# A change to a kernel

A Trainium2 kernel in Tile. Each change is traced through the code before it is run; then its result is given, and at the end why.

## The inputs

From the reference program:

~~~python
D_MODEL = 2048
BATCH = 1
SEQ = 256
DEPTH = 1
DEC_BATCH = 8
DEC_SEQ = 16
PAST_LEN = 128
CHUNK = 64
D_POOL = D_MODEL
POOL_WINDOWS = (2, 4, 8, 16)
N_POOL_GROUPS = len(POOL_WINDOWS)
POOL_GROUP = D_POOL // N_POOL_GROUPS
POOL_KEEP = max(POOL_WINDOWS) - 1
D_INNER = 2 * D_MODEL
SSD_HEAD_DIM = 64
SSD_HEADS = D_INNER // SSD_HEAD_DIM
SSD_GROUPS = 8
HEADS_PER_GROUP = SSD_HEADS // SSD_GROUPS
D_STATE = 128
CONV_W = 4
D_CONV = D_INNER + 2 * SSD_GROUPS * D_STATE
SSD_CHUNK = CHUNK
NORM_GROUP = D_INNER // SSD_GROUPS
D_FF = 4 * D_MODEL
N_BRANCH = 2
OFF_POOL = 0
OFF_Z = OFF_POOL + D_POOL
OFF_XBC = OFF_Z + D_INNER
OFF_DT = OFF_XBC + D_CONV
OFF_GATE = OFF_DT + SSD_HEADS
IN_COLS = OFF_GATE + N_BRANCH * D_MODEL
EPS = 1e-6
kernel_name = 'hybrid_pool_ssd_stream_step'
_drawn_inputs = setup_inputs
def setup_inputs(seed: int = 0) -> dict:
    key = jax.random.key(seed)
    ks = jax.random.split(key, 24)
    f32 = jnp.float32
    nrm = lambda k, shape, s: jax.random.normal(k, shape, f32) * s
    dt0 = jnp.exp(jax.random.uniform(ks[9], (DEPTH, SSD_HEADS), f32, math.log(1e-3), math.log(1e-1)))
    return {
        'x_prompt': nrm(ks[0], (BATCH, SEQ, D_MODEL), 1.0),
        'x_sample': nrm(ks[1], (DEC_BATCH, DEC_SEQ, D_MODEL), 1.0),
        'state_pool': nrm(ks[2], (DEPTH, DEC_BATCH, POOL_KEEP, D_POOL), 1.0),
        'state_conv': nrm(ks[3], (DEPTH, DEC_BATCH, CONV_W - 1, D_CONV), 1.0),
        'state_ssm': nrm(ks[4], (DEPTH, DEC_BATCH, SSD_HEADS, SSD_HEAD_DIM, D_STATE), 0.1),
        'w_in': nrm(ks[5], (DEPTH, D_MODEL, IN_COLS), D_MODEL ** -0.5),
        'pool_w': nrm(ks[6], (DEPTH, N_POOL_GROUPS, POOL_GROUP, POOL_GROUP), POOL_GROUP ** -0.5),
        'pool_scale': 1.0 + nrm(ks[7], (DEPTH, D_POOL), 0.1),
        'conv_w': nrm(ks[8], (DEPTH, CONV_W, D_CONV), CONV_W ** -0.5),
        'conv_b': nrm(ks[10], (DEPTH, D_CONV), 0.01),
        'dt_bias': dt0 + jnp.log(-jnp.expm1(-dt0)),
        'a_log': jnp.log(jax.random.uniform(ks[11], (DEPTH, SSD_HEADS), f32, 1.0, 16.0)),
        'd_skip': 1.0 + nrm(ks[12], (DEPTH, SSD_HEADS), 0.1),
        'ssd_norm': 1.0 + nrm(ks[13], (DEPTH, D_INNER), 0.1),
        'w_pool_proj': nrm(ks[14], (DEPTH, D_POOL, D_MODEL), D_POOL ** -0.5),
        'w_ssd_proj': nrm(ks[15], (DEPTH, D_INNER, D_MODEL), D_INNER ** -0.5),
        'w_out': nrm(ks[16], (DEPTH, D_MODEL, D_MODEL), D_MODEL ** -0.5),
        'g_mix_pre': 1.0 + nrm(ks[17], (DEPTH, D_MODEL), 0.1),
        'g_mix_post': 1.0 + nrm(ks[18], (DEPTH, D_MODEL), 0.1),
        'w_up': nrm(ks[19], (DEPTH, D_MODEL, D_FF), D_MODEL ** -0.5),
        'w_down': nrm(ks[20], (DEPTH, D_FF, D_MODEL), D_FF ** -0.5),
        'g_mlp_pre': 1.0 + nrm(ks[21], (DEPTH, D_MODEL), 0.1),
        'g_mlp_post': 1.0 + nrm(ks[22], (DEPTH, D_MODEL), 0.1),
    }
def setup_inputs(seed=0):
    import zlib
    import numpy as np
    out = dict(_drawn_inputs(seed))
    spreads = {}
    factors = {'conv_b': 3.425}
    for name, (base, spread) in spreads.items():
        noise = np.random.default_rng([zlib.crc32(name.encode()), seed]).standard_normal(out[name].shape)
        drawn = base * np.exp(spread * noise) if base else spread * noise
        out[name] = __import__('jax').numpy.asarray(drawn.astype(out[name].dtype))
    for name, factor in factors.items():
        out[name] = (out[name] * factor).astype(out[name].dtype)
    return out
~~~

## The kernel

This version passes the check below. Parts that the changes do not touch are left out, as marked.

~~~python
from contextlib import ExitStack, nullcontext
import concourse.bass as bass
import concourse.tile as tile
from concourse import mybir
F32 = mybir.dt.float32
F32R = mybir.dt.float32r
I32 = mybir.dt.int32
AF = mybir.ActivationFunctionType
ALU = mybir.AluOpType
PSUM = bass.MemoryType.PSUM
DRAM = bass.MemoryType.DRAM
P = 128
T = 384
TP = 256
NB = 8
# ... lines 16 to 19 left out
NH = 64
# ... lines 21 to 26 left out
V_GPRE, V_GMLP, V_PSC, V_CW, V_CB, V_NRM, V_DSK, V_DTB, V_ALOG, V_END = 0, 16, 32, 48, 240, 288, 320, 352, 353, 384
def build(ctx, tc, io):
    nc = tc.nc
    v, s, te, gp, sy = nc.vector, nc.scalar, nc.tensor, nc.gpsimd, nc.sync
    consts = ctx.enter_context(tc.tile_pool(name="consts", bufs=1))
    wpool = ctx.enter_context(tc.tile_pool(name="wpool", bufs=3))
    psum = {}
    def banks(**kinds):
        psum.pop("stack", ExitStack()).close()
        psum["stack"] = ExitStack()
        for kind, n in kinds.items():
            name = f"ps_{kind}{psum.setdefault('turn', 0)}"
            psum[kind] = psum["stack"].enter_context(tc.tile_pool(name=name, bufs=n, space=PSUM, reuse_waits="tile"))
        psum["turn"] += 1
    ctx.callback(lambda: psum["stack"].close())
    banks(mm=4, ss=4)
    dram = ctx.enter_context(tc.tile_pool(name="dram", bufs=1, space=DRAM))
    cst = consts.tile([P, 352], F32, name="cst")
    rt = consts.tile([P, 128], F32, name="rt")
    vec = consts.tile([P, V_END], F32, name="vec")
# ... lines 47 to 52 left out
    def bank(kind, name):
        return psum[kind].tile([P, 512], F32, tag=kind, name=name)
    hold = [None, None]
    def behind(ins):
        return nullcontext() if ins is None else tc.issue_after(ins.ins)
    def wfetch(src, name):
        w = wpool.tile([P, 1024], F32, tag="w", name=f"w_{name}")
        sy.dma_start(w, src)
        return w, name
    def wsplit(f):
# ... lines 63 to 65 left out
        with behind(hold[0]):
            s.activation(h, w, AF.Copy)
        with behind(hold[1]):
            v.tensor_tensor(l, w, h.bitcast(F32), ALU.subtract)
        return h, l
    def wload(src, name):
        return wsplit(wfetch(src, name))
    def mm3(out, wh, wl, xh, xl, first, last):
        te.matmul(out, wh, xh, start=first, stop=False)
        te.matmul(out, wh, xl, start=False, stop=False)
        return te.matmul(out, wl, xh, start=False, stop=last)
    def half(o, q, wl_, rhs):
        h, l = wl_
        for k in range(8):
            i = q * 8 + k
            c = slice(k * P, k * P + P)
# ... lines 82 to 84 left out
    def proj(units, rhs, name):
        o = mmtile(f"pj_{name}")[:, :T]
        for q, src in enumerate(units):
            half(o, q, ready.pop(f"{name}_{q}", None) or wload(src, f"{name}_{q}"), rhs)
        return o
    def newton(pool, ms, shape, name):
# ... lines 91 to 93 left out
        for c in (3.0, 12.0, 768.0):
# ... lines 95 to 99 left out
            v.scalar_tensor_tensor(out=y, in0=a, scalar=c, in1=y, op0=ALU.subtract, op1=ALU.mult)
        v.tensor_scalar(y, y, -1.0 / 8192.0, None, ALU.mult)
        return y
    def rms_bc(pool, sumsq, n, name, after=None, keep=None):
        st = sstile(f"st_{name}")
        for b in range(3):
            te.matmul(st[:, b * 2 : b * 2 + 2], sumsq[:, b * P : b * P + P], ones[:, :2], start=True, stop=True)
        ms = pool.tile([P, 3], F32, tag="ms", name=f"ms_{name}")
        v.tensor_scalar(ms, st[:, 0:6:2], 1.0 / n, EPS, ALU.mult, ALU.add)
        y = newton(pool, ms, [P, 3], name)
        if keep is not None:
# ... lines 111 to 115 left out
        with behind(after):
# ... lines 117 to 119 left out
    chunk = lambda nm: [[dram.tile([P, 512], F32, name=f"{nm}_scr{i}_{b}") for b in range(3)] for i in range(4)]
    pp_scr, ma_scr, gb_scr = chunk("pp"), chunk("ma"), chunk("gb")
# ... lines 122 to 125 left out
    dec_scr = dram.tile([NH, NB], F32, name="dec_scr")
    turn = [0]
    DEPTH = 4
    spare, rawp = [None], [None]
    def split4(w, name):
# ... lines 131 to 135 left out
        s.activation(h, w, AF.Copy)
        v.tensor_tensor(l, w, h.bitcast(F32), ALU.subtract)
        return h, l
    def run(items, far=8):
        units = [x for x in items if isinstance(x, tuple)]
        n = len(units)
        got, hl = [None] * n, [None] * n
        def fetch(i):
            if i < n and units[i][0]:
                got[i] = units[i][0]()
        def prep(i):
            if i < n:
                hl[i] = units[i][1](got[i])
        def begin():
            for i in range(far):
                fetch(i)
            for i in range(DEPTH):
                prep(i)
        def rest():
            i = -1
            for x in items:
                if not isinstance(x, tuple):
                    x()
                    continue
                i += 1
                _, _, mm, post, soon = x
                if mm is None:
                    continue
                fetch(i + far)
                mm(hl[i])
                if soon:
                    post()
                prep(i + DEPTH)
                if not soon:
                    post()
                hl[i] = got[i] = None
        return begin, rest
    nothing = lambda *_: None
    def token_sums(t8, sf, sh, sl, k, wait=False):
        a11, a12 = t8[:, k, :P], t8[:, 4 + k.start : 4 + k.stop, :P]
        a21, a22 = t8[:, k, P:TP], t8[:, 4 + k.start : 4 + k.stop, P:TP]
        f = [sf[:, i, :, :] for i in range(4)]
        v.tensor_tensor(f[0], a22, a21, ALU.subtract)
        v.tensor_tensor(f[3], a11, a12, ALU.subtract)
# ... lines 180 to 192 stand in the diff
        srcs = dict(zip(NAMES, src))
        def add(d, n):
            v.tensor_tensor(raw[d], raw[d], raw[n], ALU.add)
        steps = [
            ("11", True, [(0, at(0, 0)), (7, at(0, 2))], nothing),
            ("12", True, [(8, at(0, 2))], lambda: add("11", "12")),
            ("21", True, [(1, at(4, 0)), (7, at(4, 2))], nothing),
            ("22", True, [(2, sm(3)), (8, at(4, 2))], lambda: add("12", "22")),
            ("11", False, [(4, sm(0))], lambda: add("22", "11")),
            ("12", False, [(6, sm(2))], lambda: add("21", "22")),
            ("22", False, [(5, sm(1))], nothing),
            ("21", False, [(3, at(4, 1))], nothing),
        ]
        begins, ends = {7: 0, 8: 1}, {7: 2, 8: 3}
        out = []
        for j, (kd, load, uses, then) in enumerate(steps):
# ... lines 209 to 215 stand in the diff
                def prep(_, j=j, q=q, kd=kd, hc=hc, then=then):
                    hl = split4(raw[kd][:, hc], f"{nm}_{j}_{q}")
                    if q:
                        then()
                    return hl
                def mm(hl, j=j, q=q, uses=uses, outs=outs):
                    if j == 0 and q == 0:
                        t2.extend(bank(tbank, f"t2_{nm}_{i}") for i in range(2))
                    if q == 0:
                        outs += [t2[r - 7] if r >= 7 else mmtile(f"wd{nm}_{r}") for r, _ in uses]
                    wh, wl = hl
                    for k2 in range(2):
                        k = q * 2 + k2
                        c = slice(k2 * 512, k2 * 512 + 512)
                        for (r, a), o in zip(uses, outs):
                            ah, al = a(k)
                            first = k == 0 and (r < 7 or begins[r] == j)
                            fin = k == 3 and (r < 7 or ends[r] == j)
                            te.matmul(o, ah, wh[:, c], start=first, stop=False)
                            te.matmul(o, ah, wl[:, c], start=False, stop=False)
                            te.matmul(o, al, wh[:, c], start=False, stop=fin)
                def post(j=j, q=q, uses=uses, outs=outs):
                    if q == 0:
                        return
                    for (r, _), o in zip(uses, outs):
                        if r < 7 or ends[r] == j:
                            evict(r, o)
                    extra(j)
                out.append((fetch if load else None, prep, mm, post, False))
        return out
    def outward(pool, tag="ev", bufs=3):
        def go(dst, o, first, name):
            e = pool.tile([P, 512], F32, tag=tag, name=f"ev_{name}", bufs=bufs)
            s.copy(e, o)
            if first:
                gp.dma_start(dst, e)
            else:
                gp.dma_start(dst, e, accum_op=ALU.add)
        return go
    def plain_unit(src, name, lhs, o, opened, first, fin, then):
        def mm(hl):
            if opened is not None:
                o.extend(opened())
            wh, wl = hl
            for k2 in range(2):
                c = slice(k2 * 512, k2 * 512 + 512)
                for b in range(3):
                    ah, al = lhs(k2, b)
                    te.matmul(o[b], ah, wh[:, c], start=first and k2 == 0, stop=False)
                    te.matmul(o[b], ah, wl[:, c], start=False, stop=False)
                    te.matmul(o[b], al, wh[:, c], start=False, stop=fin and k2 == 1)
        return (lambda: wfetch(src, name), lambda w: split4(*w), mm, then, False)
    def moving(o, units, lhs, tail, done):
        nk = len(lhs)
        def mm(b, wh, wl, k, k2):
            t = slice(b * P, b * P + P)
            c = slice(k2 * 512, k2 * 512 + 512)
# ... lines 273 to 276 left out
        n = len(units)
        for kp in range(n - tail):
            wh, wl = wload(*units[kp])
            for k2 in range(2):
                for b in range(3):
                    mm(b, wh, wl, kp * 2 + k2, k2)
        w = [wload(*units[kp]) for kp in range(n - tail, n)]
        for b in range(3):
            for i, (wh, wl) in enumerate(w):
                for k2 in range(2):
                    mm(b, wh, wl, (n - tail + i) * 2 + k2, k2)
            done(b)
    win = io["w_in"]
    def in_units(i):
        return [win[i, 0], win[i, 1]]
    main = ExitStack()
    small = main.enter_context(tc.tile_pool(name="small", bufs=1, side="right"))
    xgp = main.enter_context(tc.tile_pool(name="xgp", bufs=1, side="right"))
# ... lines 295 to 297 left out
    pha = ExitStack()
    pa = pha.enter_context(tc.tile_pool(name="pha", bufs=2, reuse_waits="tile"))
    def xload(lo, hi):
        for k in range(lo, hi):
            x = pa.tile([P, T], F32, name=f"x{k}", bufs=1)
            sy.dma_start(x, io["xT"][k])
            xr.append(x)
    def xsplit(lo, hi):
        for k in range(lo, hi):
# ... lines 307 to 309 left out
            g1 = vec[:, V_GPRE + k : V_GPRE + k + 1]
            s.activation(h, x, AF.Copy, scale=g1)
            v.scalar_tensor_tensor(out=l, in0=x, scalar=g1, in1=h.bitcast(F32), op0=ALU.mult, op1=ALU.subtract)
            xg.append((h, l))
    gp.dma_start(vec, io["vec"])
    warm = pa.tile([P, 512], mybir.dt.bfloat16, name="warm", bufs=1)
    gp.memset(warm, 0.0)
    wt = mmtile("warm_o")
    for _ in range(NWARM):
# ... lines 319 to 322 left out
    for c in (slice(0, 512), slice(512, 1024)):
        sy.dma_start(w[:, c], win[1, 0][:, c])
        xload(len(xr), len(xr) + 4)
        s.activation(h[:, c], w[:, c], AF.Copy)
        v.tensor_tensor(l[:, c], w[:, c], h[:, c].bitcast(F32), ALU.subtract)
    w0 = h, l
# ... lines 329 to 337 left out
    half(ps, 0, w0, xg)
# ... lines 339 to 346 left out
    sy.dma_start(cst[:, :C_MASK], io["cst"][:, :C_MASK])
    sy.dma_start(cst2, io["cst"][:, C_MASK:])
# ... lines 349 to 357 left out
    s.copy(rstd, rms_bc(pa, acc, DM, "x", keep=rt[:, :3]))
    pha.close()
    def dt_phase(pb):
        ps = proj(in_units(0), xg, "dt")
        n64 = lambda nm: pb.tile([NH, T], F32, name=nm)
        dtb = vec[:NH, V_DTB : V_DTB + 1]
        alog = vec[:NH, V_ALOG : V_ALOG + 1]
        nA = pb.tile([NH, 1], F32, name="nA")
        s.activation(nA, alog, AF.Exp)
        raw, ab, e, t1, t2, q = (n64(x) for x in ("raw", "ab", "e", "t1", "t2", "q"))
        v.tensor_tensor(raw, ps[:NH], rstd[:NH], ALU.mult)
        s.activation(ab, raw, AF.Abs, bias=dtb)
        s.activation(e, ab, AF.Exp, scale=-1.0)
# ... lines 371 to 378 left out
        v.tensor_scalar(raw, raw, dtb, 0.0, ALU.add, ALU.max)
        dt, cum = n64("dt"), n64("cum")
        v.scalar_tensor_tensor(out=dt, in0=q, scalar=2.0, in1=raw, op0=ALU.mult, op1=ALU.add)
        dta, we, dtw = n64("dta"), n64("we"), n64("dtw")
        v.tensor_scalar(dta, dt, nA, -1.0, ALU.mult, ALU.mult)
        v.tensor_tensor_scan(cum, cst2[:NH, C_SCAN - C_MASK : C_SCAN - C_MASK + T], dta, 0.0, ALU.mult, ALU.add)
        sy.dma_start(cum_scr, cum)
        nb = n64("nb")
        tot = pb.tile([NH, 1], F32, name="tot")
        v.tensor_tensor(tot, cum[:, 127:128], cum[:, 255:256], ALU.add)
        v.tensor_scalar(nb[:, :P], cum[:, :P], cum[:, 127:128], -1.0, ALU.subtract, ALU.mult)
        v.tensor_scalar(we[:, :P], cum[:, :P], tot, -1.0, ALU.subtract, ALU.mult)
        v.tensor_scalar(we[:, P:TP], cum[:, P:TP], cum[:, 255:256], -1.0, ALU.subtract, ALU.mult)
        cs = cum[:, TP:].rearrange("h (b t) -> h b t", b=NB)
        last = cs[:, :, TS_ - 1 : TS_]
        v.tensor_tensor(
            we[:, TP:].rearrange("h (b t) -> h b t", b=NB), last.to_broadcast([NH, NB, TS_]), cs, ALU.subtract
        )
        s.activation(we, we, AF.Exp)
        v.tensor_tensor(dtw, dt, we, ALU.mult)
        s.activation(nb[:, TP:], cum[:, TP:], AF.Exp)
        dec = pb.tile([NH, NB], F32, name="dec")
        s.activation(dec, last.squeeze(2), AF.Exp)
        sy.dma_start(dec_scr, dec)
        sy.dma_start(decb, dec_scr.partition_broadcast(P))
        srcs = [cum[:, i * P : i * P + P] for i in range(3)] + [dt[:, i * P : i * P + P] for i in range(3)]
        srcs += [dtw[:, i * P : i * P + P] for i in range(3)] + [nb[:, :P], nb[:, TP:]]
        for r in range(2):
            part = srcs[r * 8 : r * 8 + 8]
            o = sstile(f"tk{r}")
            for i, a in enumerate(part):
                te.transpose(o[:, i * NH : i * NH + NH], a, ident[:NH, :NH])
            v.tensor_copy(
                tok[:, r * 8 : r * 8 + len(part), :].rearrange("p a h -> p (a h)"), o[:, : len(part) * NH]
            )
# ... lines 414 to 420 stand in the diff
    temp = {}
    tstack = ExitStack()
    pc1 = tstack.enter_context(tc.tile_pool(name="phc", bufs=1, reuse_waits="tile"))
    pc2 = tstack.enter_context(tc.tile_pool(name="phc2", bufs=2, reuse_waits="tile"))
    pbufs = []
    for i in range(2):
# ... lines 427 to 465 stand in the diff
        bf = pbufs[k % 2]
        pv = bf[:, 15:271]
        sv = bf[:, 271:].rearrange("p (b t) -> p b t", b=NB)
        made = []
        def scaled():
            v.tensor_tensor(pv, ps[:, :TP], rstd[:, :TP], ALU.mult)
            v.tensor_tensor(
                sv[:, :, 15:],
                ps[:, TP:].rearrange("p (b t) -> p b t", b=NB),
                rstd[:, TP:].rearrange("p (b t) -> p b t", b=NB),
                ALU.mult,
            )
        def windows():
            stg = pc2.tile([P, 9, 15], F32, tag="stg", name=f"pstg{k}")
            s.copy(stg[:, 0, :], bf[:, 256:271])
            s.copy(stg[:, 1:, :], sv[:, :, 16:])
            gp.dma_start(io["new_pool"][k], stg)
            cur, sh = bf, 1
            while sh < w:
                nx = pc2.tile([P, 519], F32, tag="win", name=f"win{k}_{sh}")
                lo = 2 * sh - 1
                v.tensor_tensor(nx[:, lo:], cur[:, lo:], cur[:, lo - sh : 519 - sh], ALU.add)
                cur, sh = nx, sh * 2
            d = pc2.tile([P, T], F32, tag="d", name=f"d{k}")
            made.append(d)
            v.scalar_tensor_tensor(
                out=d[:, :TP], in0=cur[:, 15:271], scalar=1.0 / w, in1=pv, op0=ALU.mult, op1=ALU.subtract
            )
            v.scalar_tensor_tensor(
                out=d[:, TP:].rearrange("p (b t) -> p b t", b=NB),
                in0=cur[:, 271:].rearrange("p (b t) -> p b t", b=NB)[:, :, 15:],
                scalar=1.0 / w,
                in1=sv[:, :, 15:],
                op0=ALU.mult,
                op1=ALU.subtract,
            )
            rc = cst2[:, C_RC - C_MASK + gi * 16 : C_RC - C_MASK + gi * 16 + 16]
            v.tensor_tensor(d[:, :16], cur[:, 15:31], rc, ALU.mult)
            v.tensor_tensor(d[:, :16], d[:, :16], pv[:, :16], ALU.subtract)
        def high():
            h = m1.tile([P, T], F32R, tag=f"dh{k4}", name=f"dh{k}", bufs=1)
            l = m1.tile([P, T], F32R, tag=f"dl{k4}", name=f"dl{k}", bufs=1)
            s.activation(h, made[0], AF.Copy)
            dd[gi][k4] = (h, l)
        def low():
            h, l = dd[gi][k4]
            v.tensor_tensor(l, made[0], h.bitcast(F32), ALU.subtract)
        return scaled, windows, high, low
    def map_mm(gi, hf, h, l):
        outs = []
        for n2 in range(2):
            o = bank("pl" if "pl" in psum else "mm", f"pw{gi * 4 + hf * 2 + n2}")[:, :T]
            for k in range(4):
                c = slice((n2 * 4 + k) * P, (n2 * 4 + k + 1) * P)
                mm3(o, h[:, c], l[:, c], dd[gi][k][0], dd[gi][k][1], k == 0, k == 3)
            outs.append(o)
        return outs
    def map_post(gi, hf, outs):
        for n2, o in enumerate(outs):
            n = gi * 4 + hf * 2 + n2
            ah = m1.tile([P, T], F32R, tag=f"ah{n % 8}", name=f"ah{n}")
            al = m1.tile([P, T], F32R, tag=f"al{n % 8}", name=f"al{n}")
            sc = vec[:, V_PSC + n : V_PSC + n + 1]
            s.activation(ah, o, AF.Copy, scale=sc)
            v.scalar_tensor_tensor(out=al, in0=o, scalar=sc, in1=ah.bitcast(F32), op0=ALU.mult, op1=ALU.subtract)
            A[n] = (ah, al)
    def pool_units(k):
        ps, stages = [], []
        out = []
        for q in range(2):
            def mm(hl, q=q):
                if q == 0:
                    ps.append(mmtile(f"pj_p{k}")[:, :T])
                    stages.extend(pool_post(k, ps[0]))
                half(ps[0], q, hl, xg)
            out.append((lambda q=q: wfetch(win[1 + k, q], f"p{k}_{q}"), lambda w: split4(*w), mm, nothing, False))
        return out + [lambda i=i: stages[i]() for i in range(4)]
    def map_units(gi):
        out = []
        for hf in range(2):
            outs = []
            def mm(hl, hf=hf, outs=outs):
                outs += map_mm(gi, hf, *hl)
            def post(hf=hf, outs=outs):
# ... lines 550 to 623 stand in the diff
        def keep(w, name=name):
            ready[name] = wsplit(w)
        units.append((lambda src=src, name=name: wfetch(src, name), keep, None, None, False))
    begin, rest = run(units)
    begin()
# ... lines 629 to 635 stand in the diff
    late = main.enter_context(tc.tile_pool(name="late", bufs=1, side="right"))
    tok = late.tile([P, 11, NH], F32, name="tok")
    decb = late.tile([P, NH, NB], F32, name="decb")
    with tc.tile_pool(name="phdt", bufs=1, reuse_waits="tile") as pdt:
        dt_phase(pdt)
    with tc.tile_pool(name="phd", bufs=2, reuse_waits="tile") as pd, tc.tile_pool(
        name="phd1", bufs=1, reuse_waits="tile"
    ) as pd1:
        bst = []
        for i in range(2):
            b = pd1.tile([P, 4, 2, P], F32R, name=f"bst{i}")
            gp.memset(b.bitcast(F32), 0.0)
            bst.append(b)
        cst_ = pd1.tile([P, 48, 9, 3], F32, name="cstate")
        gp.dma_start(cst_, io["state_conv"])
        cbuf = []
        for i in range(3):
            b = pd1.tile([P, 24, 19], F32, name=f"cbuf{i}")
            gp.memset(b[:, 0, :3], 0.0)
            cbuf.append(b)
        seg = lambda a: a.rearrange("p (b t) -> p b t", b=24)
        ncv = [0]
        def conv(ui, c, tag, nb):
            ps = proj(in_units(ui), xg, f"x{c}")
            b = cbuf[ncv[0] % 3]
            ncv[0] += 1
            v.tensor_tensor(b[:, :, 3:], seg(ps), seg(rstd), ALU.mult)
            s.copy(b[:, 16:, :3], cst_[:, c, 1:])
            s.copy(b[:, 1:16, :3], b[:, 0:15, 16:])
            s.copy(cst_[:, c], b[:, 15:, 16:])
            a = pd.tile([P, T], F32, tag="cacc", name=f"cacc{c}")
            w = lambda j: vec[:, V_CW + c * 4 + j : V_CW + c * 4 + j + 1]
# ... lines 668 to 673 left out
            s.activation(o, a, AF.Silu, bias=vec[:, V_CB + c : V_CB + c + 1])
            return o
        for g in range(G):
# ... lines 677 to 680 left out
            for j in range(4):
                xs.append(conv(u0 + 2 + j, g * 4 + j, "xs", 6))
# ... lines 683 to 685 left out
            for j in range(4):
# ... lines 687 to 690 left out
                zs.append(z)
# ... lines 692 to 695 left out
            s.copy(Bk.rearrange("p b n -> p (b n)"), tr[:, :TP])
            Bhl = pd.tile([P, 2, P], F32R, tag="Bhl", name=f"Bhl{g}", bufs=1)
            s.activation(Bhl[:, 0, :], tr[:, TP:T], AF.Copy)
            v.tensor_tensor(Bhl[:, 1, :], tr[:, TP:T], Bhl[:, 0, :].bitcast(F32), ALU.subtract)
            bscr = b_scr[g]
            sy.dma_start(bscr, Bhl.bitcast(F32))
            bs = bst[g % 2]
            for p4 in range(4):
                for h2 in range(2):
                    sy.dma_start(
# ... lines 706 to 709 left out
            v.tensor_tensor(
                Cm,
                CT[:, TP:].unsqueeze(1).to_broadcast([P, 2, P]),
# ... lines 713 to 716 left out
            for sb, t0, c0, n in ((0, 0, 0, 256), (1, P, 256, P), (2, TP, T, P)):
# ... lines 718 to 723 left out
            for j in range(4):
                nm = f"{g}_{j}"
                h0 = g * 8 + j * 2
                j2 = j % 2
                if j2 == 0:
                    hs = pd.tile([P, NB, 2 * P], F32, tag="hs", name=f"hs{nm}")
                    sy.dma_start(hs, io["ssm"][g * 2 + j // 2])
                    xhl = pd.tile([P, 2, 2, P], F32R, tag="xhl", name=f"xhl{nm}", bufs=1)
                cbc = pd.tile([P, 2, T], F32, tag="cbc", name=f"cbc{nm}")
                sy.dma_start(cbc, cum_scr[h0 : h0 + 2, :].partition_broadcast(P))
                tr = sstile(f"trx{nm}")
# ... lines 735 to 737 left out
                xdt = pd.tile([P, 3, P], F32, tag="xdt", name=f"xdt{nm}")
                xdw = pd.tile([P, 3, P], F32, tag="xdw", name=f"xdw{nm}")
                for o, i in ((xdt, 3), (xdw, 6)):
                    v.tensor_tensor(
                        o.rearrange("p b (h q) -> p b h q", h=2),
                        tv,
                        tok[:, i : i + 3, h0 : h0 + 2].unsqueeze(3).to_broadcast([P, 3, 2, 64]),
                        ALU.mult,
                    )
                s.activation(xhl[:, 0, j2, :], xdw[:, 2, :], AF.Copy)
                v.tensor_tensor(xhl[:, 1, j2, :], xdw[:, 2, :], xhl[:, 0, j2, :].bitcast(F32), ALU.subtract)
                E = pd.tile([P, 2, 512], F32, tag="E", name=f"E{nm}")
                for hh in range(2):
                    s.activation(
                        E[:, hh, P:TP], cbc[:, hh, P:TP], AF.Exp, bias=tok[:, 9, h0 + hh : h0 + hh + 1]
                    )
                    for b, e0 in enumerate((0, TP, T)):
                        v.tensor_scalar(
                            E[:, hh, e0 : e0 + P],
                            cbc[:, hh, b * P : b * P + P],
                            tok[:, b, h0 + hh : h0 + hh + 1],
                            0.0,
                            ALU.subtract,
# ... lines 761 to 763 left out
                s.activation(E[:, :, TP:], E[:, :, TP:], AF.Exp)
                v.tensor_tensor(E, E, cbm.unsqueeze(1).to_broadcast([P, 2, 512]), ALU.mult)
                yi = sstile(f"yi{nm}")
# ... lines 767 to 775 left out
                yis = pd.tile([P, P], F32, tag="yis", name=f"yis{nm}")
                v.tensor_tensor(
                    yis.rearrange("p (h q) -> p h q", h=2),
                    yi[:, :P].rearrange("p (h q) -> p h q", h=2),
                    tok[:, 10, h0 : h0 + 2].unsqueeze(2).to_broadcast([P, 2, 64]),
                    ALU.mult,
                )
                Y = sstile(f"Y{nm}")
                for sb, e0, c0, n in ((0, 0, 0, TP), (1, TP, P, P), (2, T, TP, P)):
# ... lines 785 to 793 left out
                te.matmul(Y[:, TP:T], yis, ident, start=False, stop=True, skip_group_check=True)
                x = xs[j]
                v.scalar_tensor_tensor(
                    out=x,
                    in0=x,
                    scalar=vec[:, V_DSK + g * 4 + j : V_DSK + g * 4 + j + 1],
# ... lines 800 to 806 left out
                else:
                    q = pd.tile([P, T], F32, tag="ysq", name=f"ysq{nm}", bufs=1)
                    s.activation(q, zs[j], AF.Square)
                    gp.tensor_tensor(ssum, ssum, q, ALU.add)
                pp = sstile(f"pp{nm}")
                for b in range(2):
                    te.matmul(pp[:, :P], xdw[:, b, :], Bk[:, b, :], start=b == 0, stop=b == 1)
                pe = pd.tile([P, P], F32, tag="pe", name=f"pe{nm}")
                s.copy(pe, pp[:, :P])
                gp.dma_start(io["new_ssm_p"][g * 4 + j], pe)
                if j2 == 1:
                    qd = g * 2 + j // 2
                    xscr = x_scr[qd]
                    sy.dma_start(xscr, xhl.bitcast(F32))
                    xst = pd.tile([P, 4, 2 * P], F32R, tag="xst", name=f"xst{nm}", bufs=1)
                    for p4 in range(4):
                        sy.dma_start(
# ... lines 824 to 826 left out
                    v.tensor_tensor(
                        hs.rearrange("p b (h q) -> p b h q", h=4),
                        hs.rearrange("p b (h q) -> p b h q", h=4),
                        decb[:, h0 - 2 : h0 + 2, :]
                        .rearrange("p h b -> p b h")
                        .unsqueeze(3)
                        .to_broadcast([P, NB, 4, 64]),
                        ALU.mult,
                    )
                    for r in range(4):
                        su = sstile(f"su{nm}_{r}")
# ... lines 838 to 841 left out
                    gp.dma_start(io["new_ssm_s"][qd], hs)
            def finish(after, g=g, zs=zs, ssum=ssum):
                bc = rms_bc(pd, ssum, 512, f"g{g}", after)
                for j in range(4):
                    i = g * 4 + j
                    v.scalar_tensor_tensor(
                        out=zs[j], in0=zs[j], scalar=vec[:, V_NRM + i : V_NRM + i + 1], in1=bc, op0=ALU.mult, op1=ALU.mult
                    )
                    gp.dma_start(a_scr[i], zs[j])
            if g == G - 1:
                finish(None)
        gp.dma_start(io["new_conv"], cst_)
    for nb in range(2):
        o = [mmtile(f"gb{nb}_{b}") for b in range(3)]
        def gated(b):
            t = late.tile([P, 512], F32, tag="gbt", name=f"gbt{nb}_{b}", bufs=2)
            s.activation(t, o[b], AF.Sigmoid, scale=rt[:, b : b + 1])
# ... lines 859 to 862 left out
    mp = mpool.enter_context(tc.tile_pool(name="mp", bufs=1, side="right", reuse_waits="tile"))
    ms_ = []
    with tc.tile_pool(name="phe", bufs=1, reuse_waits="tile") as pe1, tc.tile_pool(name="phe2", bufs=2, reuse_waits="tile") as pe2:
# ... lines 866 to 874 left out
        def merge_pair(p, sink):
            def load(r):
                a = pe2.tile([P, 512], F32, tag="sv", name=f"sv{p}_{r}", bufs=4)
                gp.dma_start(a, seven[p][r])
                return a
# ... lines 880 to 913 left out
        for nb in range(4):
# ... lines 915 to 939 left out
    res = ctx.enter_context(tc.tile_pool(name="res", bufs=1, reuse_waits="tile"))
# ... lines 941 to 944 left out
    x1_pool = x1_hold.enter_context(tc.tile_pool(name="x1p", bufs=1, reuse_waits="tile"))
# ... lines 946 to 962 left out
    with tc.tile_pool(name="phf", bufs=1, side="right", reuse_waits="tile") as pf, tc.tile_pool(
        name="phf2", bufs=2, side="right", reuse_waits="tile"
    ) as pf2:
        hm = pf.tile([P, 3, DM], F32, name="hm")
        st = pf.tile([P, 3, 4], F32, name="st1")
        ys = []
        for nb in range(4):
# ... lines 970 to 996 left out
    pga = pga_hold.enter_context(tc.tile_pool(name="pga", bufs=1, side="right", reuse_waits="tile"))
    xs2 = []
    for k in range(KD):
# ... lines 1000 to 1004 left out
        g1 = vec[:, V_GMLP + k : V_GMLP + k + 1]
# ... lines 1006 to 1008 left out
    with tc.tile_pool(name="phn", bufs=1, side="right", reuse_waits="tile") as pn, tc.tile_pool(
        name="phn2", bufs=2, side="right", reuse_waits="tile"
    ) as pn2:
        st = pn.tile([P, 3, 4], F32, name="st2")
# ... lines 1013 to 1025 left out
    pg = ctx.enter_context(tc.tile_pool(name="phg", bufs=1, reuse_waits="tile"))
    t8 = pg.tile([P, 8, T], F32, name="t8")
    sf = pg.tile([P, 4, 2, P], F32, name="sf")
    sh = pg.tile([P, 4, 4, P], F32R, name="sh")
    sl = pg.tile([P, 4, 4, P], F32R, name="sl")
    raws = ExitStack()
    rawp[0] = raws.enter_context(tc.tile_pool(name="phr", bufs=4, reuse_waits="tile"))
# ... lines 1033 to 1050 left out
    def up_units(c8, hh, skip=0):
        out = []
        for f8 in range(skip, 8):
            f = c8 * 8 + f8
            ps = []
            for q in range(2):
# ... lines 1057 to 1060 left out
                def post(f=f, f8=f8, q=q, ps=ps):
                    if q:
                        hh.append(up_evict(f, ps[0]))
# ... lines 1064 to 1067 left out
    def down_units(c8, p, hh):
        nm = f"{c8}_{p}"
# ... lines 1070 to 1083 left out
    def begin_last():
        raws.close()
        fin = ctx.enter_context(tc.tile_pool(name="fin", bufs=1, reuse_waits="tile"))
        for p in range(2):
            ac.append([fin.tile([P, 512], F32, name=f"ac{p}_{i}") for i in range(9)])
# ... lines 1089 to 1099 left out
    def enter_last():
# ... lines 1101 to 1103 left out
        lp = ctx.enter_context(tc.tile_pool(name="lastp", bufs=1, side="right", reuse_waits="tile"))
        tail["lp2"] = ctx.enter_context(tc.tile_pool(name="lastp2", bufs=2, side="right", reuse_waits="tile"))
# ... lines 1106 to 1132 left out
    def last_units(hh):
        out = []
        for nb in range(4):
# ... lines 1136 to 1145 left out
            for kp in range(4):
# ... lines 1147 to 1159 left out
                def post(nb=nb, kp=kp, o=o):
                    if nb < 2 and kp == 1:
                        merge(nb)
                    if nb < 3 and kp == 3:
                        last_done(nb, range(3), o)
# ... lines 1165 to 1182 left out
    units = up_units(0, hs_[0], 1)
# ... lines 1184 to 1189 left out
    fetch, prep, mm, post, soon = last[0]
# ... lines 1191 to 1198 left out
    begin, rest = run(units)
# ... lines 1200 to 1208 left out
    same = (i[:, None] // TS_) == (i[None, :] // TS_)
# ... lines 1210 to 1235 left out
def kernel(**inputs):
# ... lines 1237 to 1248 left out
    vec = np.zeros((P, V_END), np.float32)
# ... lines 1250 to 1293 left out
    io = {k: nc.dram_tensor(k, x.shape, F32, kind="ExternalInput").ap() for k, x in d.items()}
    for k, shp in outs.items():
        io[k] = nc.dram_tensor(k, shp, F32, kind="ExternalOutput").ap()
# ... lines 1297 to 1314 left out
~~~

## The check

Each version is built for the chip and then run in the instruction-level simulator with its race detector on. The run must end, and the outputs must be finite and agree with the reference within bounds. A version can fail by a data race, a semaphore race, a deadlock, NaN or inf, wrong values, a read of memory that it has not written, or a refusal by the build. The simulator fills memory that was never written with NaN and refuses most reads of bytes that still belong to an earlier tile. Tile gives a tile its slot at its first write; tiles of one tag take their slots in the order in which the code first writes them, while other ready work may be reordered; a deadlock over slots is found when the kernel is built. The race detector takes semaphore waits and drains, with what follows from them, as order. Queue order serves between TensorE's matmuls and transposes, except in the row-tile case below; on another engine it does not order a compute instruction's write after an earlier compute instruction's read, whatever the distance. It also counts as data races, when nothing orders them, two engines on one PSUM bank and 32-partition quadrant, reads included; two matmuls from different row tiles of one tiling mode into one bank and quadrant; and two Pool instructions in which different Q7 cores both read or both write the same 16 partitions, the cores being counted from each operand's start partition. A wait on an engine's compute instruction covers its earlier compute instructions. Most reads of SBUF or PSUM bytes last written under another tensor's name are refused, padding included.

## Change 1, to the kernel above

~~~diff
--- before.py
+++ after.py
@@ -180,13 +180,12 @@
         v.tensor_tensor(f[3], f[3], f[0], ALU.add)
         v.tensor_tensor(f[2], a11, a21, ALU.subtract)
         v.scalar_tensor_tensor(out=f[1], in0=f[0], scalar=-1.0, in1=a11, op0=ALU.mult, op1=ALU.subtract)
+        if wait:
+            return
         s.activation(sh[:, :, k, :], sf, AF.Copy)
-        low = lambda: v.tensor_tensor(sl[:, :, k, :], sf, sh[:, :, k, :].bitcast(F32), ALU.subtract)
-        if wait:
-            return low
-        low()
+        v.tensor_tensor(sl[:, :, k, :], sf, sh[:, :, k, :].bitcast(F32), ALU.subtract)
     NAMES = ("11", "12", "22", "21")
-    def fast_units(nm, src, tok, sums, tbank, evict, extra=nothing):
+    def fast_units(nm, src, tok, sums, tbank, evict, extra=nothing, ahead=None):
         raw, t2 = {}, []
         at = lambda k0, b: lambda k: tok(k0 + k, b)
         sm = lambda i: lambda k: [sums[0][:, i, k, :], sums[1][:, i, k, :]]
@@ -209,7 +208,9 @@
             outs = []
             for q in range(2):
                 hc = slice(q * 1024, q * 1024 + 1024)
-                def fetch(kd=kd, q=q, hc=hc):
+                def fetch(j=j, kd=kd, q=q, hc=hc):
+                    if j == 0 and q == 0 and ahead is not None:
+                        ahead()
                     if q == 0:
                         raw[kd] = rawp[0].tile([P, 2048], F32, tag="raw", name=f"raw{nm}_{kd}")
                     sy.dma_start(raw[kd][:, hc], srcs[kd][:, hc])
@@ -414,7 +415,7 @@
     m1_hold = ExitStack()
     m1 = m1_hold.enter_context(tc.tile_pool(name="m1", bufs=1, reuse_waits="tile"))
     spare[0] = m1
-    m1_away = outward(m1, bufs=2)
+    m1_away = outward(m1, bufs=3)
     dd = [[None] * 4 for _ in range(4)]
     A = [None] * KD
     xsum = [m1.tile([P, 4, 4, P], F32R, name=f"xs{i}") for i in "hl"]
@@ -427,39 +428,57 @@
         b = pc1.tile([P, 519], F32, name=f"pbuf{i}")
         gp.memset(b[:, :15], 0.0)
         pbufs.append(b)
-    def begin_half(kb):
-        temp["pst"] = pc1.tile([P, 8, NB, 15], F32, tag="pst", name=f"pst{kb}")
-        gp.dma_start(temp["pst"], io["state_pool"][:, kb * 8 : kb * 8 + 8])
-        st = ExitStack()
-        px = st.enter_context(tc.tile_pool(name=f"px{kb}", bufs=1, reuse_waits="tile"))
-        x8 = px.tile([P, 8, T], F32, name=f"x8_{kb}")
-        sf = px.tile([P, 4, 2, P], F32, name=f"xsf{kb}")
-        gp.dma_start(x8, io["xT"][kb * 8 : kb * 8 + 8].rearrange("k p t -> p k t"))
-        def scale(ks):
-            for k in ks:
-                g1 = vec[:, V_GPRE + kb * 8 + k : V_GPRE + kb * 8 + k + 1]
-                s.activation(x8[:, k, :], x8[:, k, :], AF.Copy, scale=g1)
-        def open_raw():
-            st.close()
-            temp["raws"] = ExitStack()
-            rawp[0] = temp["raws"].enter_context(tc.tile_pool(name=f"m1r{kb}", bufs=4, reuse_waits="tile"))
-        lows = []
-        sums = lambda lo: lows.append(token_sums(x8, sf, *xsum, slice(lo, lo + 2), wait=True))
-        return [
-            lambda: scale((0, 4)),
-            lambda: scale((1, 5)),
-            lambda: sums(0),
-            lambda: (lows[0](), scale((2, 6))),
-            lambda: scale((3, 7)),
-            lambda: sums(2),
-            lambda: (lows[1](), open_raw()),
+    rawp[0] = tstack.enter_context(tc.tile_pool(name="m1r", bufs=4, reuse_waits="tile"))
+    def x_sums(kb):
+        parts = []
+        def load():
+            for i in range(2):
+                t = rawp[0].tile([P, 2048], F32, tag="raw", name=f"x4_{kb}_{i}")
+                x4 = t[:, : 4 * T].rearrange("p (k t) -> p k t", k=4)
+                sf = t[:, 4 * T :].rearrange("p (i k t) -> p i k t", i=4, k=1)
+                for hf in range(2):
+                    k0 = kb * 8 + hf * 4 + i * 2
+                    sy.dma_start(x4[:, hf * 2 : hf * 2 + 2, :], io["xT"][k0 : k0 + 2].rearrange("k p t -> p k t"))
+                parts.append((x4, sf))
+        def scale(i):
+            for hf in range(2):
+                for k in range(2):
+                    c = V_GPRE + kb * 8 + hf * 4 + i * 2 + k
+                    x = parts[i][0][:, hf * 2 + k, :]
+                    s.activation(x, x, AF.Copy, scale=vec[:, c : c + 1])
+        def sums(i, k):
+            x4 = parts[i][0]
+            a11, a12 = x4[:, k, :P], x4[:, 2 + k, :P]
+            a21, a22 = x4[:, k, P:TP], x4[:, 2 + k, P:TP]
+            f = [parts[k][1][:, j, 0, :] for j in range(4)]
+            v.tensor_tensor(f[0], a22, a21, ALU.subtract)
+            v.tensor_tensor(f[3], a11, a12, ALU.subtract)
+            v.tensor_tensor(f[3], f[3], f[0], ALU.add)
+            v.tensor_tensor(f[2], a11, a21, ALU.subtract)
+            v.scalar_tensor_tensor(out=f[1], in0=f[0], scalar=-1.0, in1=a11, op0=ALU.mult, op1=ALU.subtract)
+        def high(i, k):
+            s.activation(xsum[0][:, :, i * 2 + k, :], parts[k][1][:, :, 0, :], AF.Copy)
+        def low(i, k):
+            o = slice(i * 2 + k, i * 2 + k + 1)
+            v.tensor_tensor(xsum[1][:, :, o, :], parts[k][1], xsum[0][:, :, o, :].bitcast(F32), ALU.subtract)
+        both = lambda f, i: lambda: (f(i, 0), f(i, 1))
+        return load, [
+            lambda: scale(0),
+            lambda: (scale(1), both(sums, 0)()),
+            both(high, 0),
+            both(low, 0),
+            both(sums, 1),
+            both(high, 1),
+            both(low, 1),
         ]
-    def end_half():
-        temp["raws"].close()
-        rawp[0] = None
     def history(k):
+        if k > 15:
+            return
+        if k % 2 == 0:
+            temp["pst"] = pc2.tile([P, 2, NB, 15], F32, tag="pst", name=f"pst{k}")
+            gp.dma_start(temp["pst"], io["state_pool"][:, k : k + 2])
         sv = pbufs[k % 2][:, 271:].rearrange("p (b t) -> p b t", b=NB)
-        s.copy(sv[:, :, :15], temp["pst"][:, k % 8])
+        s.copy(sv[:, :, :15], temp["pst"][:, k % 2])
     def pool_post(k, ps):
         gi, k4 = k // 4, k % 4
         w = WINDOWS[gi]
@@ -550,74 +569,109 @@
                 map_post(gi, hf, outs)
             out.append((lambda hf=hf: wfetch(io["pool_w"][gi, hf], f"pw{gi}_{hf}"), lambda w: split4(*w), mm, post, True))
         return out
-    def gate_units(kb):
-        fast = []
+    def fast_gates(kb, ahead=None):
+        out = []
         for p in range(3):
-            fast += fast_units(
+            out += fast_units(
                 f"f{kb}_{p}",
                 [io["w_fast"][kb, p, i] for i in range(4)],
                 lambda k, b: [y[:, b * P : b * P + P] for y in xg[kb * 8 + k]],
                 xsum,
                 "t2",
                 lambda r, o, p=p: m1_away(seven[p][r], o, kb == 0, f"f{kb}_{p}_{r}"),
+                ahead=ahead if p == 0 else None,
             )
-        slow = []
+        return out
+    def pool_products(kb):
+        out = []
+        def drain(nb, o, b):
+            m1_away(pp_scr[nb][b], o[b], kb == 0, f"pp{kb}_{nb}_{b}")
         for nb in range(4):
             o = []
             for kp in range(4):
-                def post(nb=nb, kp=kp, o=o):
-                    if kp == 3:
-                        for b in range(3):
-                            m1_away(pp_scr[nb][b], o[b], kb == 0, f"pp{kb}_{nb}_{b}")
-                slow.append(
-                    plain_unit(
-                        io["w_pp"][nb, kb * 4 + kp],
-                        f"pp{kb}_{nb}_{kp}",
-                        lambda k2, b, kp=kp: [y[:, b * P : b * P + P] for y in A[kb * 8 + kp * 2 + k2]],
-                        o,
-                        (lambda nb=nb: [bank("pl", f"pp{kb}_{nb}_{b}") for b in range(3)]) if kp == 0 else None,
-                        kp == 0,
-                        kp == 3,
-                        post,
-                    )
+                u = plain_unit(
+                    io["w_pp"][nb, kb * 4 + kp],
+                    f"pp{kb}_{nb}_{kp}",
+                    lambda k2, b, kp=kp: [y[:, b * P : b * P + P] for y in A[kb * 8 + kp * 2 + k2]],
+                    o,
+                    (lambda nb=nb: [bank("pl", f"pp{kb}_{nb}_{b}") for b in range(3)]) if kp == 0 else None,
+                    kp == 0,
+                    kp == 3,
+                    nothing,
                 )
-        return fast, slow
-    def spread(fast, slow):
-        n, m = len(fast), len(slow)
-        out = []
-        for i, u in enumerate(slow):
-            out += fast[n * i // m : n * (i + 1) // m] + [u]
+                out.append((2.3, u, [lambda nb=nb, o=o, b=b: drain(nb, o, b) for b in range(3)] if kp == 3 else [], kp == 0))
         return out
-    def pool_items(ks, extra, maps):
-        out = []
-        w0 = h0 = l0 = nothing
+    def pool_groups(ks):
+        out, late_ = [], []
         for k in ks:
             q0, q1, s1, s2, s3, s4 = pool_units(k)
-            out += [q0, w0] + extra[:1]
-            out += maps.get(k, [])
-            out += [q1, h0, s1, lambda k=k: k < 15 and history(k + 1), l0] + extra[1:2]
-            extra = extra[2:]
-            w0, h0, l0 = s2, s3, s4
-        return out + extra, [w0, h0, l0]
-    def half_items(kb, ks, extra, maps):
-        out, rest = pool_items(ks, extra, maps)
-        fast, slow = gate_units(kb)
-        out += fast[:1] + rest[:1] + fast[1:2] + rest[1:2] + fast[2:3] + rest[2:] + fast[3:8]
-        return out + map_units(2 * kb + 1) + spread(fast[8:], slow)
-    FIRST = 4
-    for f in begin_half(0):
-        f()
+            out.append((1, q0, [lambda f=late_[:1]: [g() for g in f]], False))
+            out.append((1, q1, [lambda f=late_[1:2], g=s1, k=k: ([h() for h in f], g(), history(k + 1)), *late_[2:]], False))
+            late_ = [s2, s3, s4]
+        return out, late_
+    def weave(fast, fill):
+        out, queue, credit = [], [], 0
+        fast = list(fast)
+        def put(u):
+            out.append(u)
+            if queue:
+                out.append(queue.pop(0))
+        for weight, u, tasks, tight in fill:
+            credit += weight
+            if u is None:
+                queue += tasks
+            while credit >= 1 and fast:
+                put(fast.pop(0))
+                credit -= 1
+            if u is not None:
+                if tight:
+                    out.extend(queue)
+                    queue.clear()
+                put(u)
+                queue += tasks
+        for u in fast:
+            put(u)
+        return out + queue
+    def with_maps(gi):
+        return [(1, u, [], False) for u in map_units(gi)]
+    def mixed(a, b):
+        out = []
+        for x, y in zip(a, b):
+            out += [x, y]
+        return out + a[len(b) :] + b[len(a) :]
+    FIRST = 6
+    load0, sums0 = x_sums(0)
+    load0()
     history(0)
     for k in range(FIRST):
         ps = early[k] if k < 3 else proj(in_units(1 + k), xg, f"p{k}")
         for f in pool_post(k, ps):
             f()
         history(k + 1)
-    units = half_items(0, range(FIRST, 8), [], {FIRST + 1: map_units(0)})
-    units += [end_half]
-    second = []
-    lazy = lambda i: lambda: (second.extend(begin_half(1) + [lambda: history(8)]) if i == 0 else None, second[-1]() if i == 0 else None, second[i]())
-    units += half_items(1, range(8, 16), [lazy(i) for i in range(7)], {13: map_units(2)})
+        if k == 4:
+            for hf in range(2):
+                map_post(0, hf, map_mm(0, hf, *wload(io["pool_w"][0, hf], f"pw0_{hf}")))
+    for f in sums0:
+        f()
+    head, after = pool_groups(range(FIRST, 8))
+    units = [x for _, u, tasks, _ in head for x in [u, *tasks]]
+    load1, sums1 = x_sums(1)
+    fast0, fast1 = fast_gates(0), fast_gates(1, load1)
+    tiles, after1 = pool_groups(range(8, 12))
+    tiles2, after2 = pool_groups(range(12, 16))
+    pp0, pp1 = pool_products(0), pool_products(1)
+    split = mixed(tiles, pp0[:8])
+    split[-1][2].extend(after1)
+    tiles2[-1][2].extend(after2)
+    first = [(6, None, after, False)] + with_maps(1) + split + pp0[8:]
+    turn_ = with_maps(2) + tiles2[:2]
+    second = tiles2[2:] + [(6, None, [], False)] + with_maps(3) + pp1
+    def evenly(fast, fill):
+        total = sum(f[0] for f in fill)
+        return weave(fast, [(f[0] * len(fast) / total, *f[1:]) for f in fill])
+    turn_[0][2].extend(sums1[:4])
+    turn_[1][2].extend(sums1[4:])
+    units += evenly(fast0, first) + weave([], turn_) + evenly(fast1, second)
     turn[0] = -sum(isinstance(u, tuple) for u in units) % DEPTH
     turn[0] = -len(units) % DEPTH
     for name, src in (("dt_0", win[0, 0]), ("dt_1", win[0, 1]), ("x32_0", win[17, 0])):
@@ -629,7 +683,6 @@
     with tc.manual_schedule():
         banks(mm=3, t2=2, pl=3)
         rest()
-    end_half()
     tstack.close()
     m1_hold.close()
     banks(mm=4, ss=4)
~~~

### Trace

1. Diff in order.
 - `token_sums`: `wait` now returns before `sh`/`sl` are written.
 - `fast_units`: new `ahead`, called in the first fetch, before the first `raw` tile.
 - `m1_away`: `bufs=3` for tag `ev`.
 - `begin_half`/`end_half` go. A standing pool `m1r` (tag `raw`, 4 slots of 8 KiB) and `x_sums` come, with x and its sums inside `raw` tiles.
 - `history`: loads `pst` two rows at a time from `pc2`.
 - `fast_gates`, `pool_products`, `pool_groups`, `weave`, `mixed` reorder the units.
 - `FIRST` is 6; map 0 runs in the prologue at k=4.
 - `end_half()` goes after `rest()`.

2. `x_sums` shapes. `t[:, : 4 * T]` is 1536 columns, viewed as 4x384; the remaining 512 are viewed as 4x1x128. For i=1, hf=1, kb=0, `k0` is 6, landing at `x4[:, 2:4]`. The scale column is `V_GPRE + kb*8 + hf*4 + i*2 + k`, the same row. `a11` is row i*2+k and `a12` is that row plus 4, as `t8[:, k]` and `t8[:, 4 + k]` are paired. The four combinations repeat the printed lines of `token_sums`. `high` writes `xsum[0]` at index i*2+k, and `low` uses the same index. All x columns are loaded before `scale`, and all four f slices are written before `high` reads them, so no byte is read under an older name. `sums(1, 0)` overwrites sf of part 0 only after `low(0, 0)`. Operands are VectorE and ScalarE on SBUF, which the engines accept.

3. Can map 0 still read `dd[0]`? At k=4 the loop runs all of `pool_post(4)`, including `high`, which writes `dh4` in tag `dh0` with `bufs=1`. Only then does `map_mm(0, hf, ...)` read the k=0 tile of that tag. `dd[0][0]` still names the old tile, and that tile's release depends on both map halves. So the write of `dh4` waits for these matmuls. Do the matmuls wait for `dh4`? They need `dd[0]` (k=0..3, complete), pw0 weights and `mm` banks. `ps` of p4 is released by `scaled`, which precedes `high` and needs no `dh4`. `map_post` writes fresh `ah0..3` and `al0..3` and, besides the `ah` just written, reads only PSUM and vec. Weight slots before pw0 are consumed by the p4 projection. No edge returns to `dh4`. This stretch stands before `with tc.manual_schedule()`, so the pw0 split on ScalarE may overtake the blocked copy. The hidden lines of `wsplit` (63 to 65) are not seen; on the printed lines there is no cycle.

4. Prologue to units. `sums0` runs before the units, so the x tiles of kb=0 release two slots. Units 0..3 are the k=6,7 tiles. `after` enters `weave` with weight 6. `first` totals 6+2+8+36.8 = 52.8 for 48 fast units, ratio 0.909. Credit 5.45 puts five fast units, popping windows, high and low of k=7 before map 1. So `dd[1]` is complete.

5. `raw` slots inside a pass, under manual order. A fetch precedes `mm(i)` for unit i+8, and preps then reach i+3. Product p+1's first raw (fast 16) needs the slot of "11", last used at fast 9's prep and `then`. The distance is at least 7 units, and 5 are enough. Raw 12, 21 and 22 at fast 18, 20 and 22 need fast 11, 15 and 13 at latest in some order: "22" ends at 13 and "21" at 15. Slots come free at 9, 11, 13, 15, again 7 apart.

6. `ahead` at kb=1. `second` begins with weight 48/50.8 = 0.945, so one tile precedes fast1[0]. Its index is U, after four `turn_` units and that tile. At fetch(U), preps reach U-5, the first map unit, and every fast0 unit lies earlier. All four slots are free: two x tiles, then raw 11, then raw 12 at fast1[2]. Raw 21 belongs to fast1[4]. The sequence t,f0,t,f1,t,f2,t,f3,t,f4 places it at U+8, fetched before `mm(U)`. By then `weave([], turn_)` has flushed all of `sums1`, so x tile 0 is free. Raw 22 follows likewise. No deadlock here.

7. `xsum` reuse: `sums1` writes it after the `first` weave, which holds every fast0 matmul. It finishes before fast1[0]. Right values on both sides.

8. Tasks and maps. Map 2 needs k=8..11: `after1` hangs on `pp0[7]`, and `pp0[8]` is tight, flushing it. Map 3 needs k=15: after 15q1 the queue holds five tasks (s3/s1, s4 of 14, then three). Credit is 0.669+5.669 = 6.34, giving six fast units and five pops. Complete with one to spare. `dh` of k=8 is written after map 1, and of k=12 after map 2. `A[8..11]` reuse the tags of `A[0..3]` after pp0 ends; `A[12..15]` follow too.

9. PSUM under `banks(mm=3, t2=2, pl=3)`. A map opens two `pl` banks and drains at once through `soon`. pp opens three, and its drains flush before the next `kp == 0` or at the weave's end. `mm` holds one open tile ps plus one `wd`; s1 pops one unit after q1, before the next q0 in `second`, and by the flush in `turn_`. In `split`, two fast units and a pp follow. Two of three banks live.

10. `history`. `pst` for k=2j is loaded at even k and indexed `k % 2`; k=16 returns. `history(k+1)` writes the pbuf of k-1, whose windows ran in the q0 task earlier. At 7 to 8 and 11 to 12, `after` and `after1` precede histories 9 and 13. Order kept.

11. Space: `ev` +2048 bytes, `pst` from 3840 to 1920, raw unchanged against the older peak. Net +128 bytes; the total cannot be formed. `token_sums(wait=True)` has no printed caller left; hidden callers are not seen.

12. Weighing. No step gives a certain fault. The riskiest new access is the `dh4` write ahead of map 0's reads in code. It is closed by slot release on all accessors, `dd[0][k]` holding the old tiles, and an unforced schedule there. A pass is forecast, with slot deadlock in the prologue the main remaining doubt.

Verdict before the run: it passes the check (chance of passing: 77 in 100).

### Result

The version passed the check.

## Why change 1 passed

A near version deadlocked:

~~~text
DeadlockException: Deadlock detected!
Tile rawf1_0_21_2904 (needed by I-2905, InstDMACopy from kernel.py::216) is waiting for a slot of tag 'raw' of pool 'm1r' (bufs=4); all of that tag's slots are held by rawf1_0_11_2713, rawf1_0_12_2777, x4_1_0_2707, x4_1_1_2710.
If the tiles on a line above must be live at the same time, raise bufs= for their tag or give some of them another tag.
  line 1345, in kernel: with tile.TileContext(nc) as tc, ExitStack() as ctx:
~~~

From that version to this one:

~~~diff
--- before.py
+++ after.py
@@ -664,8 +664,13 @@
     split[-1][2].extend(after1)
     tiles2[-1][2].extend(after2)
-    tiles2[0][2][:0] = sums1
-    fill = [(6, None, after, False)] + with_maps(1) + split + pp0[8:] + with_maps(2) + tiles2 + [(6, None, [], False)] + with_maps(3) + pp1
-    total = sum(f[0] for f in fill)
-    units += weave(fast0 + fast1, [(f[0] * 96 / total, *f[1:]) for f in fill])
+    first = [(6, None, after, False)] + with_maps(1) + split + pp0[8:]
+    turn_ = with_maps(2) + tiles2[:2]
+    second = tiles2[2:] + [(6, None, [], False)] + with_maps(3) + pp1
+    def evenly(fast, fill):
+        total = sum(f[0] for f in fill)
+        return weave(fast, [(f[0] * len(fast) / total, *f[1:]) for f in fill])
+    turn_[0][2].extend(sums1[:4])
+    turn_[1][2].extend(sums1[4:])
+    units += evenly(fast0, first) + weave([], turn_) + evenly(fast1, second)
     turn[0] = -sum(isinstance(u, tuple) for u in units) % DEPTH
     turn[0] = -len(units) % DEPTH
~~~

The weakest place is the second half's start. `x_sums(1)` puts `x4_1_0` and `x4_1_1` in two of the four `raw` slots. Each tile stays held until the last sums task, because `sums(1, k)`, `high(1, k)` and `low(1, k)` still use `parts[k][1]`, the tail of both.

The rule, from the message and `run`: `rest()` issues `fetch(i + far)` with `far=8` before `mm(i)`. A fetch that needs a fifth `raw` tile waits for the last reader of an old one, so in the manual order that reader must not stand on its engine behind work that needs the fetched tile.

In the near version one weave ran over `fast0 + fast1`, with ratio 96/107.6 = 0.892. Before `tiles2[0]` the credit sum reaches 49.78, so the 49th fast unit, fast1[0] at index U, is put just before it. `sums1` was queued only after `tiles2[0]`. fast1[4], which loads raw 21, lies at U+8 and is fetched at item U, before any sums task. Raw 11, raw 12 and both x tiles then hold all slots, exactly the message's four.

This version puts `sums1` on `turn_[0]` and `turn_[1]`, and `weave([], turn_)` ends with `return out + queue`. All seven tasks precede fast1, so the fetch at item U finds both x slots released. Raw 22 takes the other.

The trace in hindsight. The forecast was right. Step 6 decided it: fast1[0] at U, raw 21 at U+8 fetched before `mm(U)`, and the flush of `sums1` ahead of both. Recounting 52.8, 0.909, 50.8, 0.945, 6.34 and the net +128 bytes gives the same values. Step 12 named `dh4` in the prologue as the riskiest write; the near run broke instead at the `raw` slots that step 6 had closed. The pass settles the prologue doubt for this build. Step 3 left `wsplit`'s hidden lines open, and step 11 could not form the space total; the build accepted both. Nothing about a chip is shown (not run).

To carry over. When staging tiles share a slot tag with prefetched tiles under a manual order, place every task that last reads the staging tiles before the item whose look-ahead fetch needs one slot too many, counting the look-ahead in units.
